# A change to a kernel

A Trainium2 kernel in Tile. Each change is traced through the code before it is run; then its result is given, and at the end why.

## The inputs

From the reference program:

~~~python
D_MODEL = 1024
BATCH = 1
SEQ = 1024
DEPTH = 1
SSM_D_INNER = D_MODEL
SSM_HEAD_DIM = 64
SSM_HEADS = SSM_D_INNER // SSM_HEAD_DIM
SSM_GROUPS = 4
SSM_D_STATE = 128
SSM_CONV = 4
SSM_CHUNK = 128
SSM_CONV_DIM = SSM_D_INNER + 2 * SSM_GROUPS * SSM_D_STATE
SB_HEAD_DIM = 128
SB_HEADS = 4
SB_QBLK = 128
NSA_HEAD_DIM = 64
NSA_Q_HEADS = 8
NSA_KV_HEADS = 2
CMP_STRIDE = 16
CMP_LEN = 2 * CMP_STRIDE
SEL_BLOCK = 64
N_SEL = 8
WINDOW = 512
NSA_QBLK = 32
D_FF = 11 * D_MODEL // 4
FFN_CONV = 3
NORM_EPS = 1e-6
NEG = -1e30
BIG = 1e30
IN_SPLIT_SIZES = (SSM_D_INNER, SSM_CONV_DIM, SSM_HEADS, 3 * SB_HEADS * SB_HEAD_DIM,
                  NSA_Q_HEADS * NSA_HEAD_DIM, 6 * NSA_KV_HEADS * NSA_HEAD_DIM, 3 * NSA_Q_HEADS, 3 * D_MODEL)
D_IN = sum(IN_SPLIT_SIZES)
kernel_name = "hybrid_ssd_stickbreak_nsa_block"
~~~

The reference program's inputs, by name, type and shape:

~~~text
x: float32 [1, 1024, 1024]
pre_mix_norm: float32 [1, 1024]
w_in: float32 [1, 1024, 9000]
ssm_conv_w: float32 [1, 4, 2048]
ssm_conv_b: float32 [1, 2048]
ssm_dt_bias: float32 [1, 16]
ssm_a_log: float32 [1, 16]
ssm_d: float32 [1, 16]
ssm_norm: float32 [1, 1024]
cmp_pos_k: float32 [1, 32, 64]
cmp_w1_k: float32 [1, 2048, 64]
cmp_w2_k: float32 [1, 64, 64]
cmp_pos_v: float32 [1, 32, 64]
cmp_w1_v: float32 [1, 2048, 64]
cmp_w2_v: float32 [1, 64, 64]
w_br_ssm: float32 [1, 1024, 1024]
w_br_sb: float32 [1, 512, 1024]
w_br_nsa: float32 [1, 512, 1024]
w_out: float32 [1, 1024, 1024]
post_mix_norm: float32 [1, 1024]
pre_ffn_norm: float32 [1, 1024]
ffn_w_up: float32 [1, 1024, 5632]
ffn_conv_w: float32 [1, 3, 5632]
ffn_conv_b: float32 [1, 5632]
ffn_w_down: float32 [1, 2816, 1024]
post_ffn_norm: float32 [1, 1024]
~~~

## The kernel

This version passes the check below. Parts that the changes do not touch are left out, as marked.

~~~python
import itertools
from contextlib import ExitStack, nullcontext
import numpy as np
import concourse.bass as bass
import concourse.tile as tile
from concourse import mybir
from concourse._compat import with_exitstack
F32 = mybir.dt.float32
R32 = mybir.dt.float32r
BF = mybir.dt.bfloat16
AF = mybir.ActivationFunctionType
OP = mybir.AluOpType
# ... lines 13 to 15 left out
T = 1024
# ... lines 17 to 75 left out
    def units(w, cols, width=128):
        w = w[:, cols]
        k = w.shape[0] // 128
        u = w.shape[1] // width
        return np.ascontiguousarray(
            w.reshape(k, 128, u, width).transpose(2, 1, 0, 3).reshape(u, 128, k * width))
    def per_channel(v):
        v = v.reshape(-1, v.shape[-1] // 128, 128) if v.ndim > 1 else v.reshape(1, -1, 128)
        return v.transpose(2, 1, 0).reshape(128, -1)
    g = {k: np.asarray(v) for k, v in a.items()}
    x = g.pop("x")[0]
    g = {k: v[0] for k, v in g.items()}
    w = g["w_in"]
    ar = np.arange
    XB, SB, NQ, NK, NG, MG, DT = 1024, 3088, 4624, 5136, 5904, 5928, 3072
    cols = [NK + ar(128), NK + 128 + ar(128)]
    for h in range(4):
        cols += [SB + 512 * s + 128 * h + ar(128) for s in range(3)]
    for q in range(4):
        cols += [XB + 256 * q + ar(256), XB + 1024 + 128 * q + ar(128), XB + 1536 + 128 * q + ar(128),
                 256 * q + ar(256)]
    cols += [MG + ar(3072)]
    wfm = units(w, np.concatenate(cols))
    tm = np.concatenate([NQ + ar(512), NK + 256 + ar(128), NK + 512 + ar(128), NK + 384 + ar(128),
                         NK + 640 + ar(128), DT + ar(16), NG + ar(24)])
    out = {}
    for i, (c0, c1) in enumerate(TM_CHUNKS):
        u = w[:, tm[c0:c1]].reshape(4, 2, 128, c1 - c0).transpose(0, 2, 1, 3)
        out[f"wtm{i}"] = np.ascontiguousarray(u.reshape(4, 128, 2 * (c1 - c0)))
    xorder = np.concatenate([np.r_[2 * q:2 * q + 2, 8 + q, 12 + q] for q in range(4)])
    ch = (xorder[:, None] * 128 + ar(128)).reshape(-1)
    forder = np.stack([ar(NFF), NFF + ar(NFF)], 1).reshape(-1)
    fch = (forder[:, None] * 128 + ar(128)).reshape(-1)
    pv = np.concatenate([
        per_channel(g["pre_mix_norm"]), per_channel(g["pre_ffn_norm"]), per_channel(g["ssm_norm"]),
        per_channel(np.repeat(g["ssm_d"], 64)), per_channel(g["ssm_conv_w"][:, ch]),
        per_channel(g["ssm_conv_b"][ch]), per_channel(g["ffn_conv_w"][:, fch]),
        per_channel(g["ffn_conv_b"][fch]), per_channel(g["post_mix_norm"]),
        per_channel(g["post_ffn_norm"])], axis=1)
    assert pv.shape == (128, PV_N)
    up = g["ffn_w_up"]
    dn = g["ffn_w_down"]
    dns = [units(dn[c * 128:(c + n) * 128], ar(DM)) for c, n in DOWN]
    dns7 = [np.ascontiguousarray(dn[c * 128:(c + 4) * 128].reshape(2, 2, 128, 2, 2, 2, 128)
                                 .transpose(3, 5, 2, 1, 4, 0, 6).reshape(2, 2, 128, 1024)) for c in DOWN7]
    out.update(
        xT=np.ascontiguousarray(x.T), wfm=wfm, pv=np.ascontiguousarray(pv),
        hv=np.ascontiguousarray(np.stack([g["ssm_dt_bias"], g["ssm_a_log"]])),
        pos=np.ascontiguousarray(np.tile(np.stack([g["cmp_pos_k"], g["cmp_pos_v"]]).transpose(2, 0, 1), (2, 1, 1))
                                 .reshape(128, 64)),
        w1=np.ascontiguousarray(np.stack([g["cmp_w1_k"], g["cmp_w1_v"]]).reshape(2, 16, 2, 64, 64)
                                .transpose(0, 2, 3, 1, 4).reshape(2, 128, 1024)),
        w2=np.ascontiguousarray(np.stack([g["cmp_w2_k"], g["cmp_w2_v"]])),
        wb_ssm=units(g["w_br_ssm"], ar(DM)), wb_sb=units(g["w_br_sb"], ar(DM)),
        wb_nsa=units(g["w_br_nsa"], ar(DM)), wo=units(g["w_out"], ar(DM)),
        wup=units(up, fch), **{f"wdn{i}": d for i, d in enumerate(dns)},
        **{f"wds{i}": d for i, d in enumerate(dns7)})
    return out
TM_CHUNKS = [(0, 256), (256, 512), (512, 768), (768, 1064)]
DOWN7 = [6, 10, 14, 18]
DOWN = [(0, 2), (2, 4)]
LAST = [(0, 512), (512, 768), (768, 1024)]
START_GATES = 1
N_GATES = 12
SB_GATES = (12, 14, 16, 18, 22, 24)
SB_LATE = 24
SB_BACK = 3
NSA_FILL = (2, 0)
NSA_SLOTS = 10
NSA_START = 13
NSA_LAG = 3
NSA_EARLY = 0
NSA_AHEAD = 3, 2
NSA_SWITCH = (10, 2)
MM_LAG = 3
SB_FILL = (2.2, 2.2, 2.2, 2)
SSD_AT = (0, 1, 8, 9)
SSD_AHEAD = 6
SSD_FROM = 1
SSD_FILL = 2, 2
# ... lines 156 to 162 stand in the diff
U1_BUFS = 2
SNAPS = 6
OSQ = 6
ORDER7 = (1, 2, 6, 7, 5, 4, 3)
N_FIRST = 4
SB_SLO = 1
SB_WLO = 0
O_POOL = (0, 2)
H_POOL = (0, 1, 3, 5)
T_POOL = (range(8), (0, 1, 2))
T_AT = 3
@with_exitstack
def trunk(ctx: ExitStack, tc: tile.TileContext, A: dict, outT: bass.AP, dbg=None):
    nc = tc.nc
    act = nc.scalar.activation
    V, P = nc.vector, nc.gpsimd
    in_order = [False]
    def pe(f):
        def g(*a, **k):
            i = f(*a, **k)
            return tc.keep_in_program_order(i) if in_order[0] else i
        return g
    mm, tr = pe(nc.tensor.matmul), pe(nc.tensor.transpose)
    def fl(ap):
        return ap.bitcast(F32)
    cp = ctx.enter_context(tc.tile_pool(name="const", reuse_waits="tile", bufs=1))
    dram = ctx.enter_context(tc.tile_pool(name="scratch", reuse_waits="tile", bufs=1, space=DRAM))
    wp = ctx.enter_context(tc.tile_pool(name="w", reuse_waits="tile", bufs=1))
    TABLE = "natural_log_exp_and_others"
    nc.scalar.preload_act_table_set(TABLE)
    mixers = ExitStack()
    tp = mixers.enter_context(tc.tile_pool(name="tables", side="right", reuse_waits="tile", bufs=1))
    tab = tp.tile([128, C_N], F32, name="tab")
    pv = cp.tile([128, PV_N], F32, name="pv")
    ones = cp.tile([128, 128], F32, name="ones")
    V.memset(ones, 1.0)
    eps = cp.tile([128, 1], F32, name="eps")
    V.memset(eps, EPS)
    ident = cp.tile([128, 128], F32, name="ident")
    tri_i = tab[:, C_TI:C_TI + 128]
    rtab = tp.tile([128, 256], R32, name="rtab")
    tri_s_r, neg_tri_r = [rtab[:, 128 * i:128 * (i + 1)] for i in range(2)]
    sb_mask = tab[:, C_SM:C_SM + 256]
    def rsqrt_mean(r, v, ps, n):
        act(r, ps, AF.Ln, scale=1.0 / n, bias=eps)
        V.tensor_scalar(v, ps, 1.0 / n, EPS, op0=OP.mult, op1=OP.add)
        act(r, r, AF.Exp, scale=-0.5)
        V.tensor_tensor(v, v, r, op=OP.mult)
        V.scalar_tensor_tensor(v, v, -0.5, r, op0=OP.mult, op1=OP.mult)
        return V.scalar_tensor_tensor(r, v, 1.5, r, op0=OP.add, op1=OP.mult)
    def sigmoid(dst, src):
        act(dst, src, AF.Exp, scale=-1.0)
        act(dst, dst, AF.Ln, bias=1.0)
        act(dst, dst, AF.Exp, scale=-1.0)
    def pvc(base, i, n=1):
        return pv[:, base + i:base + i + n]
    scr = {}
    def scratch(name, shape):
        scr[name] = dram.tile(shape, F32, name=name, tag=name)
        return scr[name]
    y_d = scratch("y_d", [16 * 128, T])
    yl_d = scratch("yl_d", [4 * 128, T])
    g_d = scratch("g_d", [24 * 128, T])
    x1_d = scratch("x1_d", [DM, T])
    if dbg is not None:
        dbg.update(scr)
    def load_w(src, n, tiles=None, raw=None):
        if raw is None:
            raw = wp.tile([128, n], F32, name="wraw", bufs=2)
        nc.sync.dma_start(raw, src)
        hi, lo = tiles or (wp.tile([128, n], R32, name="whi", bufs=2), wp.tile([128, n], R32, name="wlo", bufs=2))
        act(hi, raw, AF.Copy)
        w = n if tiles else 256
        for c in range(0, n, w):
            s = slice(c, c + w)
            (V if tiles else P).tensor_tensor(lo[:, s], raw[:, s], fl(hi[:, s]), op=OP.subtract)
        return hi, lo
    def fm_unit(pool, w, rhs, nk, halves=(0, 1)):
        hi, lo = w
        out = []
        for h in halves:
            ps = pool.tile([128, 512], F32, name="dense", tag="dense")
            for k in range(nk):
                s = slice(k * 128, (k + 1) * 128)
                for a, b in ((hi, 0), (hi, 1), (lo, 0)):
                    mm(ps, a[:, s], rhs(k, h)[b], start=k == 0 and a is hi and b == 0, stop=k == nk - 1 and a is lo)
            out.append(ps)
        return out
    def half_unit(pool, w, rhs, nk, h, out):
        ps = pool.tile([128, 512], F32, name="dense", tag="dense")
        out.append(ps)
        hi, lo = w
        for k in range(nk):
            s = slice(k * 128, (k + 1) * 128)
            for a, b in ((hi, 0), (hi, 1), (lo, 0)):
                mm(ps, a[:, s], rhs(k, h)[b], start=k == 0 and a is hi and b == 0, stop=k == nk - 1 and a is lo)
            yield
    def hs(h):
        return slice(h * 512, (h + 1) * 512)
    def conv(o, h, ps, taps, bias, halo):
        n = len(taps) - 1
        act(o, ps, AF.Identity, bias=bias, scale=taps[0])
        if h == 0:
            V.tensor_copy(halo[:, :n], ps[:, 512 - n:])
        for d in range(1, n + 1):
            V.scalar_tensor_tensor(o[:, d:], ps[:, :512 - d], taps[d], o[:, d:], op0=OP.mult, op1=OP.add)
            if h == 1:
                V.scalar_tensor_tensor(o[:, :d], halo[:, n - d:n], taps[d], o[:, :d], op0=OP.mult, op1=OP.add)
    st1 = ctx.enter_context(ExitStack())
    hx = ExitStack()
    hp = hx.enter_context(tc.tile_pool(name="hT", reuse_waits="tile", bufs=1))
    h_hi = hp.tile([128, 8, T], R32, name="h_hi")
    h_lo = hp.tile([128, 8, T], R32, name="h_lo")
    psd = st1.enter_context(tc.tile_pool(name="psd", reuse_waits="tile", bufs=2, space=PSUM))
    psa = st1.enter_context(tc.tile_pool(name="psa", reuse_waits="tile", bufs=1, space=PSUM))
    def h_rhs(k, h):
        s = slice(h * 512, (h + 1) * 512)
        return h_hi[:, k, s], h_lo[:, k, s]
    PS_BUFS = dict(s=2, t=2, o=1, b=1)
    def ps_(tag, dt=F32):
        return psa.tile([128, 512], dt, name="ps_" + tag, tag=tag, bufs=PS_BUFS[tag])
    def ps_s():
        return ps_("s")
    def ps_t():
        return ps_("t")
    def ps_o():
        return ps_("o")
    def ps_b(dt=F32):
        return ps_("b", dt)
    def ps_tb():
# ... lines 293 to 315 stand in the diff
        s = slice((k % 2) * n, (k % 2 + 1) * n)
        ts = slice(t * 128, (t + 1) * 128)
# ... lines 318 to 324 stand in the diff
    nc.scalar.dma_start(pv, A["pv"])
    nc.scalar.dma_start(ident, A["c_tab"][:, 0:128])
    for h in range(2):
        for k in range(8):
            x = x_t(F32)
            nc.sync.dma_start(x, A["xT"][k * 128:(k + 1) * 128, hs(h)])
            xs[h].append(x)
            if h == 0 and k in (1, 3, 5):
                tm0.append(tm_part(0, k // 2 + 1, V, tmw))
    nc.sync.dma_start(tab, A["c_tab"][:, 128:])
    V.tensor_copy(rtab, tab[:, C_TS:C_TS + 256])
    factor = []
    def first_half(h, tiles):
        ss = n1p.tile([128, 512], F32, name="ss", bufs=2)
        for k in range(8):
            x, hi = xs[h][k], h_hi[:, k, hs(h)]
            act(hi, x, AF.Copy, scale=pre[:, k:k + 1])
            V.scalar_tensor_tensor(h_lo[:, k, hs(h)], x, pre[:, k:k + 1], fl(hi), op0=OP.mult, op1=OP.subtract)
            if k == 0:
                act(ss, x, AF.Square)
            else:
                sq = n1p.tile([128, 512], F32, name="sq", bufs=2)
# ... lines 347 to 352 stand in the diff
                for m, ps in enumerate(pss):
                    tm_products(ps, 0, tm0, 4 * h + n + m, k)
            yield pss
        yield ss
    def ps_d():
        return psd.tile([128, 512], F32, name="dense", tag="dense")
    def norm(h, ss):
        ps = ps_d()
        for n in range(4):
            mm(ps[:, n:n + 1], ss[:, n * 128:(n + 1) * 128], ones[:, 0:1], start=True, stop=True)
        rt, rq = [n1p.tile([128, 4], F32, name=f"r{n}", bufs=2) for n in "tq"]
        factor.append(rsqrt_mean(rt, ps[:, 4:8], ps[:, 0:4], DM))
        V.tensor_scalar(rq, rt, 0.125, None, op0=OP.mult)
        rb = n1p.tile([128, 4, 128], F32, name="rb")
        act(rb, rt[:, :, None].to_broadcast([128, 4, 128]), AF.Copy)
        r = ps_b()
        for n in range(4):
# ... lines 370 to 376 stand in the diff
        for k in range(8):
# ... lines 378 to 384 stand in the diff
        for n, ps in enumerate(itertools.chain(*pss)):
# ... lines 386 to 399 stand in the diff
        for h in range(2):
            ps, = fm_unit(psd, w, h_rhs, 8, halves=(h,))
            evict(h, ps)
            yield
    def fine_steps(u, evict):
        w = load_w(A["wfm"][u], 1024)
        for h in range(2):
            out = []
            yield from half_unit(psd, w, h_rhs, 8, h, out)
            evict(h, out[0])
    class Fill:
        def __init__(self, *gens):
            self.g = itertools.chain(*gens)
        def take(self, n):
            for _ in itertools.islice(self.g, n):
                pass
        def rest(self):
            for _ in self.g:
                pass
    turn = [0]
    def weights7(wx, src0, src1, n):
        raws = []
        for m, src in enumerate((src0, src1)):
            raw = (wx if turn[0] % 3 == 2 else wp).tile([128, 1024], F32, name="wraw", bufs=1 + (turn[0] % 3 < 2))[:, :2 * n]
            turn[0] += 1
            nc.sync.dma_start(raw, src)
            raws.append(raw)
        a11, a12, a21, a22 = [r[:, s] for r in raws for s in (slice(0, n), slice(n, 2 * n))]
        whi, wlo = [wp.tile([128, 1024], R32, name=f"w{x}", bufs=2)[:, :2 * n] for x in ("hi", "lo")]
        ahi, alo = [wx.tile([128, 512], R32, name=f"a{x}", bufs=1)[:, :n] for x in ("hi", "lo")]
        act(whi, raws[0], AF.Copy)
        P.tensor_tensor(wlo, raws[0], fl(whi), op=OP.subtract)
        f31, f24 = [wx.tile([128, 1024], F32, name=f"uf{x}", bufs=1)[:, :2 * n] for x in range(2)]
        (h31, l31), (h24, l24) = [[wx.tile([128, 1024], R32, name=f"u{x}")[:, :2 * n] for x in ("hi", "lo")]
                                  for _ in range(2)]
        u3, u1, u2, u4 = [x[:, s] for x in (f31, f24) for s in (slice(0, n), slice(n, 2 * n))]
        P.tensor_tensor(u1, a21, a22, op=OP.add)
        P.tensor_tensor(u2, u1, a11, op=OP.add)
        P.tensor_tensor(u4, u2, a12, op=OP.add)
        act(h24, f24, AF.Copy)
        P.tensor_tensor(l24, f24, fl(h24), op=OP.subtract)
        P.tensor_tensor(u3, a11, a21, op=OP.add)
        act(h31, f31, AF.Copy)
        P.tensor_tensor(l31, f31, fl(h31), op=OP.subtract)
        act(ahi, a22, AF.Copy)
        P.tensor_tensor(alo, a22, fl(ahi), op=OP.subtract)
        lo, up = slice(0, n), slice(n, 2 * n)
        return {1: (whi[:, lo], wlo[:, lo]), 2: (whi[:, up], wlo[:, up]), 3: (h24[:, up], l24[:, up]),
                4: (ahi, alo), 5: (h31[:, up], l31[:, up]), 6: (h24[:, lo], l24[:, lo]), 7: (h31[:, lo], l31[:, lo])}
    def product(ps, w, rhs, q, first):
        hi, lo = w[q]
        for k, b in enumerate(rhs[q]):
            s = slice(k * 128, (k + 1) * 128)
            for n, (x, y) in enumerate(((hi, b[0]), (hi, b[1]), (lo, b[0]))):
                mm(ps, x[:, s], y, start=first and k == 0 and n == 0, stop=k == len(rhs[q]) - 1 and n == 2,
                   skip_group_check=True)
    def combos(b11, b12, b21, b22, eng):
        eng.tensor_tensor(b22, b12, b22, op=OP.subtract)
        eng.tensor_tensor(b12, b11, b12, op=OP.subtract)
        eng.tensor_tensor(b11, b22, b11, op=OP.subtract)
        eng.tensor_tensor(b21, b11, b21, op=OP.add)
    gp = hx.enter_context(tc.tile_pool(name="gp", reuse_waits="tile", bufs=2))
    def gates(j0, j1, steps=unit_steps):
        for j in range(j0, j1):
            def evict(h, ps):
                e = gp.tile([128, 512], F32, name="gate_e")
                sigmoid(e, ps)
                nc.sync.dma_start(g_d[j * 128:(j + 1) * 128, hs(h)], e)
# ... lines 468 to 475 stand in the diff
            combos(*b, V)
            for q, n, h in ((1, 0, 0), (2, 4, 0), (3, 4, 1)):
                rhs[q][k] = h_rhs(k + n, h)
            for q, t in zip((6, 5, 4, 7), b):
                rhs[q][k] = t
        for q in (6, 7, 5, 4):
            for k in range(4):
                t, hi, lo = rhs[q][k], x_t(), x_t()
                act(hi, t, AF.Copy)
                V.tensor_tensor(lo, t, fl(hi), op=OP.subtract)
                rhs[q][k] = hi, lo
        Fill(gates(0, START_GATES)).rest()
        def snap(ps):
            t = x_t(F32)
            act(t, ps, AF.Copy)
            return t
        for q, m in itertools.product(range(4), (0, 2, 1)):
            u0 = 6 * q + 2 * m
            halos = [ev.tile([128, 4], F32, name="halo", bufs=4) for _ in range(2)]
            def evict(n, h, ps):
                o = ev.tile([128, 512], F32, name="o")
                if m < 2:
                    cu = q * 4 + 2 * m + n
                    conv(o, h, ps, [pvc(PV_CW, 4 * cu + 3 - d) for d in range(4)], pvc(PV_CB, cu), halos[n])
                act(o, o if m < 2 else ps, AF.Silu)
                nc.sync.dma_start(s_d[(u0 + n) * 128:(u0 + n + 1) * 128, hs(h)], o)
            w = weights7(wx, A["wfm"][U_SSM + u0], A["wfm"][U_SSM + u0 + 1], 512)
            x, y, z, v = ps_d(), ps_s(), ps_t(), (ps_o, ps_b)[m % 2]()
            product(x, w, rhs, 1, True)
            s1 = snap(x)
            product(y, w, rhs, 2, True)
            V.tensor_tensor(y, y, s1, op=OP.add)
            evict(0, 0, y)
            product(x, w, rhs, 6, False)
            s2 = snap(x)
            product(z, w, rhs, 7, True)
            product(x, w, rhs, 5, False)
            s3 = snap(x)
            product(v, w, rhs, 4, True)
            V.tensor_tensor(s2, z, s2, op=OP.subtract)
            V.tensor_tensor(v, v, s2, op=OP.add)
            evict(1, 0, v)
            V.tensor_tensor(z, z, s3, op=OP.subtract)
            evict(1, 1, z)
            product(x, w, rhs, 3, False)
            evict(0, 1, x)
    ssm_units()
    tc.keep_in_program_order(nc.scalar.preload_act_table_set(TABLE))
    early.close()
    both = ExitStack()
    keep = both.enter_context(tc.tile_pool(name="keep", side="right", reuse_waits="tile", bufs=1))
    dte = keep.tile([128, 2, 8, 16], F32, name="dte")
    dta = keep.tile([128, 8, 16], F32, name="dta")
    acu = keep.tile([128, 8, 16], F32, name="acu")
    eac = keep.tile([128, 8, 16], F32, name="eac")
    eend = keep.tile([128, 8, 16], F32, name="eend")
    ac_d = dram.tile([3, 8, 16, 128], BF, name="ac_d", tag="ac_d")
    sel = keep.tile([24, 8], BF, name="sel")
    V.tensor_tensor(sel, ident[0:24, 0:8], ident[0:24, 8:16], op=OP.add)
    V.tensor_tensor(sel, sel, ident[0:24, 16:24], op=OP.add)
    ident_b = keep.tile([128, 128], BF, name="ident_b")
    V.tensor_copy(ident_b, ident)
    mask_d = keep.tile([128, 128], BF, name="mask_d")
    V.tensor_copy(mask_d, tab[:, C_MD:C_MD + 128])
    nsa = ExitStack()
    nsa_stage(nc, tc, nsa, locals())
    nsa.close()
    hd = both.enter_context(tc.tile_pool(name="sb_ssd", side="right", reuse_waits="tile", bufs=2))
    def row_t(dt=F32):
        return hd.tile([128, 512], dt, name="row", bufs=26)
    def ssm_rows(q, ns, row=row_t, halves=(0, 1)):
        for h, n in itertools.product(halves, ns):
            r = ssm[q].setdefault(n, [])
            assert len(r) == h
            r.append(row())
            nc.sync.dma_start(r[h], s_d[(6 * q + n) * 128:(6 * q + n + 1) * 128, hs(h)])
    ssm = [{} for _ in range(4)]
    sb = ExitStack()
    sb_stage(nc, tc, sb, locals())
    sb.close()
    hx.close()
    st2 = ExitStack()
    lop = st2.enter_context(tc.tile_pool(name="lo", reuse_waits="tile", bufs=1))
    third = both.enter_context(tc.tile_pool(name="third", side="right", reuse_waits="tile", bufs=2))
    def third_t(dt=F32):
        return third.tile([128, 512], dt, name="third", bufs=16)
    def lo_t(dt=R32):
        return lop.tile([128, 512], dt, name="lo", bufs=16)
# ... lines 564 to 572 left out
def nsa_stage(nc, tc, es, env):
    E = L(env)
    A, act, V, P, mm, tr, fl = E.A, E.act, E.V, E.P, E.mm, E.tr, E.fl
    ident, ps_s, ps_t, ps_o, ps_b, ps_tb = E.ident, E.ps_s, E.ps_t, E.ps_o, E.ps_b, E.ps_tb
    kp = es.enter_context(tc.tile_pool(name="nsa_k", reuse_waits="tile", bufs=1))
    V_hi = kp.tile([128, 8, 2, 2, 65], R32, name="V_hi")
    V_lo = kp.tile([128, 8, 2, 2, 65], R32, name="V_lo")
# ... lines 580 to 595 left out
    tmw = start.enter_context(tc.tile_pool(name="tm_w2", side="right", reuse_waits="tile", bufs=1))
    early = ExitStack()
    wk = early.enter_context(tc.tile_pool(name="nsa_w", side="right", reuse_waits="tile", bufs=1))
    ks_ = ExitStack()
    kt = ks_.enter_context(tc.tile_pool(name="nsa_kt", side="right", reuse_waits="tile", bufs=1))
# ... lines 601 to 611 left out
    ck = ck_.enter_context(tc.tile_pool(name="cmp", reuse_waits="tile", bufs=1))
# ... lines 613 to 615 left out
    for s in range(2):
# ... lines 617 to 622 left out
        def evict(h, ps):
            for b, g, q in itertools.product(range(2), range(2), range(2)):
# ... lines 625 to 627 left out
        for _ in E.unit_steps(E.U_CMP + s, evict):
# ... lines 629 to 636 left out
        pt = ps_b()
# ... lines 638 to 642 left out
        pk = ps_b()
# ... lines 644 to 655 left out
    kg = es.enter_context(tc.tile_pool(name="nsa_kg", reuse_waits="tile", bufs=1))
    K1 = [kg.tile([128, T], R32, name=f"K1_{a}") for a in range(2)]
    K2 = [kg.tile([128, T], R32, name=f"K2_{a}") for a in range(2)]
    kx_ = ExitStack()
    kx = kx_.enter_context(tc.tile_pool(name="nsa_kx", reuse_waits="tile", bufs=1))
# ... lines 661 to 665 left out
    def keys(g):
        for a in range(2):
            k1, k2 = (K1[a], K2[a]) if g == 0 else (kx.tile([64, T], R32, name="k1"), kx.tile([128, T], R32, name="k2"))
            for c in range(2):
                p = ps_s()
# ... lines 671 to 685 left out
    E.token_major(2, E.load_tm(2, tmw), ev_keys)
# ... lines 687 to 690 left out
    E.token_major(3, E.load_tm(3, tmw), ev_values)
# ... lines 692 to 707 left out
    early.close()
    start.close()
    wk = es.enter_context(tc.tile_pool(name="nsa_q", reuse_waits="tile", bufs=2))
# ... lines 711 to 713 left out
    def compressed(g, i):
# ... lines 715 to 719 left out
        pq = ps_b()
# ... lines 721 to 725 left out
        ps = pq[:, 256:]
# ... lines 727 to 732 left out
        V.tensor_tensor(ps, ps, bias, op=OP.add)
# ... lines 734 to 762 left out
        pt = ps_b()
# ... lines 764 to 776 left out
        Q1 = wk.tile([128, 512], R32, name="Q1", bufs=4)
        Q2 = wk.tile([128, 512], R32, name="Q2", bufs=4)
        p1 = ps_b()
# ... lines 780 to 786 left out
        p2 = ps_b(BF)
# ... lines 788 to 791 left out
    def maxima(g, i):
# ... lines 793 to 796 left out
        for h in range(4):
            for a in range(2):
                lo, hi = k0s[a] * 128, (i + 1) * 128
                parts = [(lo, hi)] if hi - lo <= 512 else [(lo, lo + (hi - lo) // 256 * 128),
                                                          (lo + (hi - lo) // 256 * 128, hi)]
                for n, (c0, c1) in enumerate(parts):
                    pm = ps_t()
# ... lines 804 to 814 left out
        pz = ps_t()
        p3 = pz[:, :256].bitcast(BF)
        m = pz[:, 256:264].rearrange("p (h a) -> p h a", a=2)
        V.tensor_reduce(m, mx, axis=AX, op=OP.max)
# ... lines 819 to 827 left out
    def attend():
        run = []
        def score(g, i, a, kb):
            Q1, Q2, _ = res[g, i]
            pz = ps_s()
# ... lines 833 to 843 left out
            hi = wk.tile([128, 512], R32, name="wT_hi", bufs=W_BUFS[1])
            lo = wk.tile([128, 512], R32, name="wT_lo", bufs=W_BUFS[2])
# ... lines 846 to 849 left out
        def value(w, g, i, a, kb):
# ... lines 851 to 857 left out
            if kb == i:
                oT = wk.tile([128, 512], F32, name="oT", bufs=2)
                act(oT[:65], po[0][:65], AF.Copy)
                later.append((1, lambda: merge(oT, g, i, a)))
        def merge(oT, g, i, a):
            y = res[g, i][2]
            pb = ps_s()
# ... lines 865 to 867 left out
            f = wk.tile([128, 4], F32, name="of")
# ... lines 869 to 872 left out
            if a == 1:
                later.append((2, lambda: finish(g, i, y)))
        def finish(g, i, y):
            pt = ps_s()
# ... lines 877 to 884 left out
        while True:
# ... lines 886 to 888 left out
            wait.append(b and (score(*b), *b))
# ... lines 890 to 900 left out
    next(att)
    slot = [0]
    class Stream:
        def __init__(self, make, ok):
            self.make, self.ok, self.g, self.done, self.at = make, ok, None, 0, 0
        def step(self, n, m=0):
# ... lines 907 to 910 left out
            if next(self.g, 0) == 0:
# ... lines 912 to 919 left out
    for n in range(-2, 17):
# ... lines 921 to 925 left out
        slots = NSA_START if n < 0 else NSA_LAG + 6 if n == 16 else max(NSA_SLOTS - (n in (8, 9)), nb + (nb in (10, 11)))
        it = iter(blocks)
        blocks = [next(it) if (m + 1) * nb // slots > m * nb // slots else None for m in range(slots)]
# ... lines 929 to 931 left out
        for m, b in enumerate(blocks):
# ... lines 933 to 941 left out
            next(att)
# ... lines 943 to 950 left out
    ps = ps_b()
# ... lines 952 to 971 left out
def sb_stage(nc, tc, es, env):
    E = L(env)
    A, act, V, P, mm, tr, fl = E.A, E.act, E.V, E.P, E.mm, E.tr, E.fl
    ident, ps_s, ps_t, ps_o, ps_b = E.ident, E.ps_s, E.ps_t, E.ps_o, E.ps_b
    row_t = E.row_t
    wks = [es.enter_context(tc.tile_pool(name=f"sb_w{c}", reuse_waits="tile", bufs=2)) for c in range(2)]
    def project(h, res):
        res.extend([row_t(R32) for _ in range(2)] for _ in range(6))
# ... lines 980 to 996 left out
            pt = E.psd.tile([128, 512], F32, name="dense", tag="dense")
# ... lines 998 to 1002 left out
        for n, ev in enumerate((ev_q, ev_k, ev_v)):
            yield from E.fine_steps(E.U_SB + 3 * h + n, ev)
    def chain(h, c, ps_z, ps_out, q_hi, q_lo, k_hi, k_lo, v_hi, v_lo):
# ... lines 1006 to 1034 left out
        def carry(kb):
# ... lines 1036 to 1041 left out
            s_hi = tl("s_hi", R32)
            s_lo = tl("s_lo", R32)
# ... lines 1044 to 1047 left out
        def value(kb):
# ... lines 1049 to 1053 left out
            w_hi = tl("w_hi", R32)
            w_lo = tl("w_lo", R32)
# ... lines 1056 to 1060 left out
            last.append(i)
# ... lines 1062 to 1066 left out
        y_hi, y_lo = tl("w_hi", R32), tl("w_lo", R32)
        act(y_hi, po, AF.Copy)
        V.tensor_tensor(y_lo, po, fl(y_hi), op=OP.subtract)
# ... lines 1070 to 1072 left out
    def attend(h, fill, late, *qkv):
        gens = [chain(h, 1, ps_s, ps_o, *qkv), chain(h, 0, ps_t, ps_b, *qkv)]
        n = m = i = 0
        while gens:
            for x in list(gens):
                if len(gens) == 2 and x is gens[1] and n % 2:
                    continue
                if next(x, 0) == 0:
# ... lines 1081 to 1103 left out
def ssd_stage(nc, tc, es, env):
    E = L(env)
    A, act, V, P, mm, tr, fl = E.A, E.act, E.V, E.P, E.mm, E.tr, E.fl
    ident, ps_s, ps_t, ps_o, ps_b, pvc = E.ident, E.ps_s, E.ps_t, E.ps_o, E.ps_b, E.pvc
    y1p = es.enter_context(tc.tile_pool(name="ssd_y1", reuse_waits="tile", bufs=1))
    wk = es.enter_context(tc.tile_pool(name="ssd_w", reuse_waits="tile", bufs=2))
    yb = [es.enter_context(tc.tile_pool(name="ssd_y0", reuse_waits="tile", bufs=1)), y1p]
# ... lines 1111 to 1116 left out
    def scan(q, x0, x1, B, C):
        xs = x0, x1
        first_ce = ce_t()
        states = []
        hs = slice(4 * q, 4 * q + 4)
        ac = acs[q]
        def front(c):
# ... lines 1124 to 1131 left out
            act_marks.append(act(df, df, AF.Exp, scale=-1.0))
# ... lines 1133 to 1137 left out
            pt = ps_t()
            for n in range(2):
                tr(pt[:, n * 128:(n + 1) * 128], xs[n][h][:, cs], ident)
            tr(pt[:, 256:384], B[h][:, cs], ident)
            mm(pt[:, 384:512], B[h][:, cs], C[h][:, cs], start=True, stop=True)
            if c == 0:
                states.append(wk.tile([128, 4, 64], F32, name="state"))
# ... lines 1145 to 1148 left out
            V.tensor_tensor(xd, pt[:, None, :256].rearrange("p a (h d) -> p a h d", h=4).to_broadcast([128, 2, 4, 64]),
                            E.dte[:, :, c, hs, None].to_broadcast([128, 2, 4, 64]), op=OP.mult)
            dve_marks.append(V.tensor_tensor(dec, dec, Bc[:, 1:2, :].to_broadcast([128, 4, 128]), op=OP.mult))
            return c, h, cs, xd, dec, ce, Bc
        def back(c, h, cs, xd, W, ce, Bc):
            state = states[0]
            sf = state.rearrange("p h d -> p (h d)")
            bank = (ps_o if q % 2 else ps_b)()
# ... lines 1157 to 1162 left out
            if c < 7:
# ... lines 1164 to 1168 left out
                else:
                    P.tensor_tensor(state, state, E.eend[:, c, hs, None].to_broadcast([128, 4, 64]), op=OP.mult)
                    V.tensor_tensor(sf, sf, pst, op=OP.add)
            for n in range(2):
                x = xs[n][h][:, cs]
                V.scalar_tensor_tensor(x, x, pvc(PV_D, 2 * q + n), bank[:, n * 128:(n + 1) * 128],
                                       op0=OP.mult, op1=OP.add)
        def norm(h):
            zs = [held[q][n][h] for n in (4, 5)]
            for n, z in enumerate(zs):
                (V if h and q > 1 else P).tensor_tensor(xs[n][h], xs[n][h], z, op=OP.mult)
                act(z, xs[n][h], AF.Square)
            V.tensor_tensor(zs[0], zs[0], zs[1], op=OP.add)
            later.append([SSD_LATE[0], sums, h, zs])
        def sums(h, zs):
            ps = ps_t()
# ... lines 1185 to 1190 left out
            later.append([SSD_LATE[1], out, h, zs, ps])
        def out(h, zs, ps):
# ... lines 1193 to 1195 left out
            for n, z in enumerate(zs):
                V.scalar_tensor_tensor(z, xs[n][h], pvc(PV_SSM, 2 * q + n), ps, op0=OP.mult, op1=OP.mult)
                hi, lo = [(E.third_t if q % 2 else E.row_t)(R32) for _ in range(2)]
# ... lines 1199 to 1225 left out
    def fetch(k0, h):
        out = []
        for k in range(4):
            hi, lo = [yb[h].tile([128, 512], R32, name="y", bufs=8) for n in range(2)]
            loaded.append(nc.sync.dma_start(fl(lo), E.y_d[(k0 + k) * 128:(k0 + k + 1) * 128, E.hs(h)]))
            out.append((hi, lo))
        return out
    def split(ys):
        for hi, lo in ys:
# ... lines 1235 to 1237 left out
    def sb_rows(h):
        out = []
        for k in range(4):
            hi, lo = [yb[h].tile([128, 512], R32, name="y", bufs=8) for n in range(2)]
            for t, d, k0 in ((hi, E.y_d, 8), (lo, E.yl_d, 0)):
                loaded.append(nc.sync.dma_start(fl(t), d[(k0 + k) * 128:(k0 + k + 1) * 128, E.hs(h)]))
            out.append((hi, lo))
        return out
    class Bank:
        def tile(self, *a, **k):
            return ps_s()
    def two_units(br, j0):
        raw = E.wp.tile([128, 1024], F32, name="wraw", bufs=2)
        hi, lo = [E.wp.tile([128, 1024], R32, name=f"w{n}", bufs=2) for n in ("hi", "lo")]
        for m in range(2):
            nc.sync.dma_start(raw[:, E.hs(m)], A["wb_nsa" if br == 2 else "wb_sb"][j0 + m])
        act(hi, raw, AF.Copy)
        for c in range(0, 1024, 256):
            s = slice(c, c + 256)
            P.tensor_tensor(lo[:, s], raw[:, s], fl(hi[:, s]), op=OP.subtract)
        return hi, lo
    def branches(ys):
        pairs = [(br, j0) for br in (2, 1) for j0 in range(0, 8, 2)]
        parts = [(0, 0), (1, 0), (0, 1), (1, 1)] + [(n, h) for n in range(2, 8) for h in range(2)]
        order = [(pairs[n][0], pairs[n][1] + m, h) for n, h in parts for m in range(2)]
        order += [(0, j, 0) for j in range(4)]
        es = []
        def gate_rows():
            if order:
                br, j, h = order.pop(0)
                e = E.row_t()
                es.append((e, nc.sync.dma_start(e, E.g_d[(br * 8 + j) * 128:(br * 8 + j + 1) * 128, E.hs(h)])))
# ... lines 1270 to 1272 left out
        ws = {0: two_units(*pairs[0])}
        for n, h in parts:
            br, j0 = pairs[n]
            if n + 1 not in ws:
                ws[n + 1] = two_units(*pairs[n + 1]) if n < 7 else E.load_w(A["wb_ssm"][0], 1024)
            for m in range(2):
# ... lines 1279 to 1282 left out
                yield from E.half_unit(Bank(), [x[:, E.hs(m)] for x in ws[n]], lambda k, _: ys[br, h][k], 4, h, out)
# ... lines 1284 to 1291 left out
        def evict(j):
# ... lines 1293 to 1298 left out
        for j, k in enumerate((6, 4)):
            w = ws[8] if j == 0 else E.load_w(A["wb_ssm"][j], 1024)
            gens.append(E.half_unit(Bank(), w, lambda k, h: E.ys[k, h], 8, 0, outs[j]))
            yield from itertools.islice(gens[j], k)
        for j, g in enumerate(gens):
            yield from g
            evict(j)
        for j in range(2, 4):
# ... lines 1307 to 1309 left out
            evict(j)
    held = E.ssm
# ... lines 1312 to 1323 left out
    while n == 0 or any(gens):
# ... lines 1325 to 1328 left out
        for q, at in enumerate(SSD_AT):
# ... lines 1330 to 1333 left out
            if gens[q]:
                for m in range(1 + (n > at)):
                    with ExitStack() as behind:
# ... lines 1337 to 1339 left out
                        ended = next(gens[q], 0) == 0
# ... lines 1341 to 1353 left out
def tail_stage(nc, tc, es, env):
    E = L(env)
    A, act, V, P, mm, tr, fl, pvc = E.A, E.act, E.V, E.P, E.mm, E.tr, E.fl, E.pvc
    load_w, fm_unit = E.load_w, E.fm_unit
    mp = es.enter_context(tc.tile_pool(name="hi", reuse_waits="tile", bufs=1))
    def hi_t(dt=R32):
        return mp.tile([128, 512], dt, name="hi", bufs=16)
    lo_t = E.lo_t
    mix, h2 = {}, {}
    hs = E.hs
    br = ExitStack()
    bt = br.enter_context(tc.tile_pool(name="br", reuse_waits="tile", bufs=4))
    E.st1.close()
    psd = es.enter_context(tc.tile_pool(name="psd2", reuse_waits="tile", bufs=6, space=PSUM))
    psn = es.enter_context(tc.tile_pool(name="psn", reuse_waits="tile", bufs=2, space=PSUM))
    order = [(j, 0) for j in range(4)] + [(j, 1) for j in (2, 3, 0, 1)]
    order += [(j0 + m, h) for j0 in (4, 6) for h in range(2) for m in range(2)]
    for j, h in order:
        if h == 0 and j in E.begun:
            e = E.part[h, j]
        else:
            e = bt.tile([128, 512], F32, name="ge")
            nc.sync.dma_start(e, E.g_d[j * 128:(j + 1) * 128, hs(h)])
# ... lines 1377 to 1381 left out
        hi, lo = mix[h, j] = hi_t(), lo_t()
        act(hi, e, AF.Copy)
        V.tensor_tensor(lo, e, fl(hi), op=OP.subtract)
# ... lines 1385 to 1387 left out
    up_ = es.enter_context(tc.tile_pool(name="up", side="right", reuse_waits="tile", bufs=U_BUFS))
    op2 = es.enter_context(tc.tile_pool(name="o", reuse_waits="tile", bufs=1))
    def x_t(dt=R32):
        return op2.tile([128, 512], dt, name="x", bufs=26)
    op = ExitStack()
    ow = op.enter_context(tc.tile_pool(name="ow", reuse_waits="tile", bufs=2))
    rows, w_o = [], {}
    for h in range(2):
        o = [x_t(F32) for _ in range(8)]
        rows.append(o)
# ... lines 1398 to 1429 left out
        if h == 1:
            sums.append(psn.tile([128, 512], F32, name="psn", tag="psn"))
        for j in range(8):
            x = ow.tile([128, 512], F32, name="ox", bufs=8)
            nc.sync.dma_start(x, A["xT"][j * 128:(j + 1) * 128, hs(h)])
# ... lines 1435 to 1439 left out
            else:
                sq = ow.tile([128, 512], F32, name="osq", bufs=OSQ)
                act(sq, o[j], AF.Square)
                sqs.append(sq)
                sum_up(sqs, j)
            nc.sync.dma_start(E.x1_d[j * 128:(j + 1) * 128, hs(h)], o[j])
# ... lines 1446 to 1460 left out
    wx = wx_.enter_context(tc.tile_pool(name="wx", reuse_waits="tile", bufs=2))
    fw = es.enter_context(tc.tile_pool(name="ffn", side="right", reuse_waits="tile", bufs=1))
    def bank():
        return psd.tile([128, 512], F32, name="dense", tag="dense")
# ... lines 1465 to 1486 left out
    def gated(f, h, st):
        m = st[0, h]
        gate_marks.append(V.tensor_tensor(m, st["gelu", h], st[1, h], op=OP.mult))
        if not in_pairs(f):
            nc.sync.dma_start(m_d[f * 128:(f + 1) * 128, hs(h)], m)
# ... lines 1492 to 1500 left out
        if f % 2 and h:
            later.extend(combine(p, even[0], even[1], st[0, 0], m))
# ... lines 1503 to 1527 left out
    def early7(src0, src1):
        a11, a12, a21, a22 = [up_.tile([128, 512], F32, name="snap", bufs=SNAPS) for _ in range(4)]
        for t, src, h in ((a21, src1, 0), (a22, src1, 1), (a11, src0, 0), (a12, src0, 1)):
            nc.sync.dma_start(t, src[:, hs(h)])
        ahi, alo = [wx.tile([128, 512], R32, name=f"a{x}", bufs=1) for x in ("hi", "lo")]
        f31, f24 = [wx.tile([128, 1024], F32, name=f"uf{x}", bufs=1) for x in range(2)]
        (h31, l31), (h24, l24) = [[wx.tile([128, 1024], R32, name=f"u{x}") for x in ("hi", "lo")] for _ in range(2)]
        u3, u1, u2, u4 = [x[:, hs(h)] for x in (f31, f24) for h in range(2)]
        P.tensor_tensor(u1, a21, a22, op=OP.add)
        P.tensor_tensor(u2, u1, a11, op=OP.add)
        P.tensor_tensor(u4, u2, a12, op=OP.add)
        act(h24, f24, AF.Copy)
        P.tensor_tensor(l24, f24, fl(h24), op=OP.subtract)
        P.tensor_tensor(u3, a11, a21, op=OP.add)
        act(h31, f31, AF.Copy)
        P.tensor_tensor(l31, f31, fl(h31), op=OP.subtract)
        act(ahi, a22, AF.Copy)
        P.tensor_tensor(alo, a22, fl(ahi), op=OP.subtract)
        def rest():
            whi, wlo = [E.wp.tile([128, 1024], R32, name=f"w{x}", bufs=2) for x in ("hi", "lo")]
            for h, a in enumerate((a11, a12)):
                act(whi[:, hs(h)], a, AF.Copy)
                P.tensor_tensor(wlo[:, hs(h)], a, fl(whi[:, hs(h)]), op=OP.subtract)
            return {1: (whi[:, hs(0)], wlo[:, hs(0)]), 2: (whi[:, hs(1)], wlo[:, hs(1)]),
                    3: (h24[:, hs(1)], l24[:, hs(1)]), 4: (ahi, alo), 5: (h31[:, hs(1)], l31[:, hs(1)]),
                    6: (h24[:, hs(0)], l24[:, hs(0)]), 7: (h31[:, hs(0)], l31[:, hs(0)])}
        return rest
    def up_pair(f, rhs, between=None, w=None):
        st = {}
        w = w or E.weights7(wx, A["wup"][2 * f], A["wup"][2 * f + 1], 512)
# ... lines 1558 to 1562 left out
        V.tensor_tensor(y, y, s1, op=OP.add)
# ... lines 1564 to 1570 left out
        V.tensor_tensor(s2, z, s2, op=OP.subtract)
# ... lines 1572 to 1574 left out
        V.tensor_tensor(v, v, s2, op=OP.add)
        conv(2 * f + 1, 0, v, st)
        V.tensor_tensor(z, z, s3, op=OP.subtract)
# ... lines 1578 to 1592 left out
    parts = []
    for k in range(4):
# ... lines 1595 to 1605 left out
        parts += [(5, k, t1, hi_t), (4, k, t4, lo_t)]
    for q, k, t, place in sorted(parts, key=lambda x: (-x[0], x[1])):
# ... lines 1608 to 1612 left out
        hi, lo = hi_t(), lo_t()
        return split_to(hi, lo, src)
    def split_to(hi, lo, src, by_psum=False):
# ... lines 1616 to 1621 left out
        V.tensor_tensor(lo, whole, fl(hi), op=OP.subtract)
        return hi, lo
    def m_split(f, h):
        return split_in(m_d[f * 128:(f + 1) * 128, hs(h)])
# ... lines 1626 to 1635 left out
    def weights(c, d):
        return E.weights7(wx, A[f"wds{c}"][d, 0], A[f"wds{c}"][d, 1], 512)
# ... lines 1638 to 1661 left out
    def down_first(f0, nf, ms):
        n = nf * 128
        for j in range(8):
            raw = E.wp.tile([128, 1024], F32, name="wraw", bufs=2)[:, :n]
            nc.sync.dma_start(raw, A["wdn0"][j])
            hi, lo = [up_.tile([128, n], R32, name=f"f{x}", bufs=2) for x in ("hi", "lo")]
            act(hi, raw, AF.Copy)
            P.tensor_tensor(lo, raw, fl(hi), op=OP.subtract)
            pss = fm_unit(psd, (hi, lo), lambda k, h: ms[f0 + k, h], nf)
            for h, ps in enumerate(pss):
                a = x_t(F32)
                acc[h].append(a)
# ... lines 1674 to 1694 left out
    ws = []
    def w_split(j, place):
        ws.append(load_w(A[f"wdn{last}"][j], 512, place, up_.tile([128, 512], F32, name="snap", bufs=SNAPS)))
# ... lines 1698 to 1706 left out
    x1p = es.enter_context(tc.tile_pool(name="x1", reuse_waits="tile", bufs=1))
    x1s = [x1p.tile([128, 8, 512], F32, name=f"x1_{h}") for h in range(2)]
    with tc.issue_after(late.ins):
        for h in range(2):
            nc.sync.dma_start(x1s[h], E.x1_d[:, hs(h)].rearrange("(a p) t -> p a t", p=128))
# ... lines 1712 to 1714 left out
        ps, r = [psn.tile([128, 512], F32, name="psn", tag="psn") for _ in range(2)]
# ... lines 1716 to 1725 left out
        ps = ps[:, :W]
        v = up_.tile([128, 512], F32, name="u1", bufs=U1_BUFS)[:, :W]
        act(v, ps, AF.Identity, scale=1.0 / DM, bias=E.eps)
        act(ps, ps, AF.Ln, scale=1.0 / DM, bias=E.eps)
        act(ps, ps, AF.Exp, scale=-0.5)
        V.tensor_tensor(v, v, ps, op=OP.mult)
        V.scalar_tensor_tensor(v, v, -0.5, ps, op0=OP.mult, op1=OP.mult)
        V.scalar_tensor_tensor(ps, v, 1.5, ps, op0=OP.add, op1=OP.mult)
# ... lines 1734 to 1743 left out
    for s0, s1 in LAST:
# ... lines 1745 to 1755 left out
        for j in range(8):
            ps = bank()
            hi, lo = ws[j]
# ... lines 1759 to 1766 left out
            if wide or j > 0:
                sq = up_.tile([128, 512], F32, name="snap", bufs=SNAPS)
                act(sq[:, :W], a, AF.Square)
                if wide:
                    sqs.append(sq)
# ... lines 1772 to 1782 left out
def kernel(**inputs):
# ... lines 1784 to 1788 left out
    A = {k: nc.dram_tensor("in_" + k, v.shape, mybir.dt.from_np(v.dtype), kind="ExternalInput").ap()
# ... lines 1790 to 1795 left out
~~~

## The check

Each version is built for the chip and then run in the instruction-level simulator with its race detector on. The run must end, and the outputs must be finite and agree with the reference within bounds. A version can fail by a data race, a semaphore race, a deadlock, NaN or inf, wrong values, a read of memory that it has not written, or a refusal by the build. The simulator fills memory that was never written with NaN and refuses most reads of bytes that still belong to an earlier tile. Tile gives a tile its slot at its first write; tiles of one tag take their slots in the order in which the code first writes them, while other ready work may be reordered; a deadlock over slots is found when the kernel is built.

## Change 1, to the kernel above

~~~diff
--- before.py
+++ after.py
@@ -156,7 +156,10 @@
 SSD_LATE = 1, 0
 SSD_ROWS = {3: [(2, range(4), (0,))], 5: [(3, range(4), (0,))], 7: [(2, range(4), (1,)), (3, range(4), (1,))],
             11: [(2, (4, 5), (0,)), (3, (4, 5), (0,))], 14: [(2, (4, 5), (1,)), (3, (4, 5), (1,))]}
-X_BUFS = 36
+X_FIRST = 16
+X_LAST = 20
+TM_FIRST = 6
+H_LO_POOL = (), (3, 7)
 W_BUFS = (3, 4, 4)
 U_BUFS = 4
 U0_BUFS = 6
@@ -293,23 +296,28 @@
         return ps_("t", BF)
     early = ExitStack()
     xp = early.enter_context(tc.tile_pool(name="xt", side="right", reuse_waits="tile", bufs=1))
+    wx0 = early.enter_context(tc.tile_pool(name="wx0", side="right", reuse_waits="tile", bufs=2))
+    ev = early.enter_context(tc.tile_pool(name="ev", side="right", reuse_waits="tile", bufs=2))
+    x_pools, x_turn = [(xp, X_FIRST)], itertools.count()
     def x_t(dt=R32):
-        return xp.tile([128, 512], dt, name="x", bufs=X_BUFS)
+        pool, n = x_pools[next(x_turn) % (X_FIRST + X_LAST) >= X_FIRST]
+        return pool.tile([128, 512], dt, name="x", bufs=n)
     start = ExitStack()
     tmw = start.enter_context(tc.tile_pool(name="tm_w", side="right", reuse_waits="tile", bufs=1))
     n1 = ExitStack()
     n1p = n1.enter_context(tc.tile_pool(name="n1", side="right", reuse_waits="tile", bufs=1))
     def tm_part(ci, p, eng, tmw, queue=nc.sync):
         n = 2 * (TM_CHUNKS[ci][1] - TM_CHUNKS[ci][0])
-        raw = tmw.tile([128, 592], F32, name="traw", bufs=2)[:, :n]
+        w, bufs = (512, TM_FIRST) if ci < 2 else (592, 4)
+        raw = tmw.tile([128, w], F32, name="traw", bufs=2)[:, :n]
         queue.dma_start(raw, A[f"wtm{ci}"][p])
-        hi = tmw.tile([128, 592], R32, name="thi", bufs=4)[:, :n]
-        lo = tmw.tile([128, 592], R32, name="tlo", bufs=4)[:, :n]
+        hi = tmw.tile([128, w], R32, name="thi", bufs=bufs)[:, :n]
+        lo = tmw.tile([128, w], R32, name="tlo", bufs=bufs)[:, :n]
         act(hi, raw, AF.Copy)
         eng.tensor_tensor(lo, raw, fl(hi), op=OP.subtract)
         return hi, lo
-    def load_tm(ci, pool):
-        return [tm_part(ci, p, P, pool) for p in range(4)]
+    def load_tm(ci, pool, parts=range(4)):
+        return [tm_part(ci, p, P, pool) for p in parts]
     def tm_products(ps, ci, ws, t, k):
         n = TM_CHUNKS[ci][1] - TM_CHUNKS[ci][0]
         hi, lo = ws[k // 2]
@@ -318,7 +326,7 @@
         for m, (a, b) in enumerate(((h_hi, hi), (h_hi, lo), (h_lo, hi))):
             mm(ps[:, :n], a[:, k, ts], b[:, s], start=k == 0 and m == 0, stop=k == 7 and m == 2)
     q_d = scratch("q_d", [2, 8, 128, 256])
-    xs, tm0 = [[], []], []
+    xs, tm0, tm1 = [[], []], [], []
     pre = cp.tile([128, 8], F32, name="pre")
     nc.scalar.dma_start(pre, A["pv"][:, PV_PRE:PV_PRE + 8])
     tm0.append(tm_part(0, 0, V, tmw, nc.scalar))
@@ -347,6 +355,8 @@
                 act(sq, x, AF.Square)
                 with tc.issue_after(factor[0].ins) if h == 1 and k >= 3 else nullcontext():
                     V.tensor_tensor(ss, ss, sq, op=OP.add)
+        if h == 1:
+            tm1.extend(load_tm(1, tmw, range(TM_FIRST - 4)))
         for n in range(0, 4, len(tiles[0])):
             pss = [f() for f in tiles[n // len(tiles[0])]]
             for k in range(8):
@@ -370,7 +380,7 @@
             tr(r[:, n * 128:(n + 1) * 128], rb[:, n, :], ident)
         return rq, r
     def q_out(ci, t, ps, scale):
-        q = tmw.tile([128, 256], F32, name="q_out", bufs=2)
+        q = tmw.tile([128, 256], F32, name="q_out", bufs=4)
         act(q, ps[:, :256], AF.Copy, scale=scale)
         nc.scalar.dma_start(q_d[ci, t], q)
     def normalise(h, r):
@@ -378,7 +388,7 @@
             x = xs[h][k]
             V.scalar_tensor_tensor(x, x, pvc(PV_PRE, k), r, op0=OP.mult, op1=OP.mult)
             act(h_hi[:, k, hs(h)], x, AF.Copy)
-            (P if k % 2 else V).tensor_tensor(h_lo[:, k, hs(h)], x, fl(h_hi[:, k, hs(h)]), op=OP.subtract)
+            (P if k in H_LO_POOL[h] else V).tensor_tensor(h_lo[:, k, hs(h)], x, fl(h_hi[:, k, hs(h)]), op=OP.subtract)
     for h, tiles in ((0, [[ps_s, ps_s, ps_t, ps_t]]), (1, [[ps_o, ps_d], [ps_s, ps_s]])):
         *pss, ss = first_half(h, tiles)
         rq, r = norm(h, ss)
@@ -386,14 +396,15 @@
             q_out(0, 4 * h + n, ps, rq[:, n:n + 1])
         normalise(h, r)
     n1.close()
-    def token_major(ci, ws, evict):
+    def token_major(ci, ws, evict, banks=(ps_t, ps_s) * 4):
         for t in range(8):
-            ps = (ps_t, ps_s)[t % 2]()
+            ps = banks[t]()
             for k in range(8):
                 tm_products(ps, ci, ws, t, k)
             evict(t, ps)
-    token_major(1, load_tm(1, tmw), lambda t, ps: q_out(1, t, ps, 0.125))
+    token_major(1, tm1 + load_tm(1, tmw, range(TM_FIRST - 4, 4)), lambda t, ps: q_out(1, t, ps, 0.125), (ps_t, ps_t, ps_b, ps_t, ps_s, ps_t, ps_s, ps_t))
     start.close()
+    x_pools.append((early.enter_context(tc.tile_pool(name="xu", side="right", reuse_waits="tile", bufs=1)), X_LAST))
     U_CMP, U_SB, U_SSM, U_GATE = 0, 2, 14, 38
     def unit_steps(u, evict):
         w = load_w(A["wfm"][u], 1024)
@@ -468,8 +479,7 @@
             yield from steps(U_GATE + j, evict)
     s_d = scratch("s_d", [24 * 128, T])
     def ssm_units():
-        wx = early.enter_context(tc.tile_pool(name="wx0", side="right", reuse_waits="tile", bufs=2))
-        ev = early.enter_context(tc.tile_pool(name="ev", side="right", reuse_waits="tile", bufs=2))
+        wx = wx0
         rhs = {q: [None] * 4 for q in range(1, 8)}
         for k in range(4):
             b = [xs[h][k + n] for n in (0, 4) for h in range(2)]
~~~

### Trace

1. The diff, hunk by hunk.
 - Constants: `X_BUFS = 36` becomes `X_FIRST = 16` and `X_LAST = 20`. `TM_FIRST = 6` and `H_LO_POOL` are new.
 - Pools `wx0` and `ev` open early, before `tm_w` and `n1`. `x_t` picks a pool by a running count. `tm_part` gets width 512 and 6 buffers when `ci < 2`, else 592 and 4. `load_tm` takes `parts`.
 - `tm1` list added. Two parts of chunk 1 are loaded inside `first_half(1, ...)`.
 - `q_out` goes from 2 to 4 buffers. The engine of the `h_lo` subtraction changes by half.
 - `token_major` takes a bank list. Chunk 1 uses t, t, b, t, s, t, s, t.
 - After `start.close()` a pool `xu` of 20 slots is appended to `x_pools`.
 - `ssm_units` takes `wx = wx0` and the outer `ev`.

2. Pool nesting and space. On the right side the order is `xt`, `wx0`, `ev`, `tm_w`, `n1`. `n1` closes, then `start` closes, then `xu` opens, so the stack order holds.
 Early peak above the constants: `xt` 32 KiB, `wx0` 32 (one `wraw` 4, `ahi`+`alo` 4, two `uf` 8, `uhi`+`ulo` at two buffers 16), `ev` about 4, `tm_w` 4 + 12 + 12 + 4 = 32, `n1` about 10. That is about 110 KiB beside `hT` and `w`.
 In the SSM phase the x tiles take 32 + 40 = 72 KiB, plus 32 and 4, which is 108. The old version had 72 + 32 + 4 and also `gp`, 4 KiB. The early phase runs before `gp` opens, so it stays about 2 KiB under a total that the old version already holds. No space refusal follows.

3. Weight parts. Chunks 0 and 1 are 256 columns wide, so `n = 512` and `w = 512` is exact. For chunk 3, n = 2·296 = 592, which takes the 592 branch.
 `thi`/`tlo`: tm0 uses 4 slots and tm1 parts 0 and 1 use slots 5 and 6. Parts 2 and 3 wait for two tm0 parts, whose last readers are the h = 1 products of `first_half`. Those products need x tiles and banks, none of which waits for tm1 parts 2 and 3. No cycle here.
 Do the added ACT copies and Pool subtractions read written bytes? `raw` is filled by its DMA just before, and `load_tm` passes `P` with SBUF operands only, which GpSimd may access.

4. `H_LO_POOL = (), (3, 7)`. For h = 0 every subtraction goes to `V`, for h = 1 only k = 3 and 7 go to `P`. Operands are SBUF tiles `h_lo`, `x`, `h_hi`; none is in PSUM. The operand tiles are the same as before, and Tile generates the semaphores. Nothing comes of it.

5. Banks of `token_major(1, ...)`. `ps_b` at t = 2 needs the single "b" bank, held by `r` of `norm(1)`. Its last reader is `normalise(1, r)`, which comes before `token_major(1, ...)` in the code and reads none of its products. At t = 0, 1 and 3 "t" has two slots; the third use waits for `q_out` of t = 0, which needs a `q_out` slot freed by its DMA. This closes: `act(q, ps[:, :256], ...)` is the only reader and depends on nothing later. Every banks entry is called as `banks[t]()`, eight entries for eight trips.

6. `x_t` early trips. `x_pools[next(x_turn) % (X_FIRST + X_LAST) >= X_FIRST]`: the loads of `xs` are 2·8 = 16 calls, turns 0 to 15, all below 16, so index 0, `xt`. No other call appears before the append, so index 1 is not reached while the list has one entry. No index error.

7. `x_t` in the split loop of `ssm_units`: `for q in (6, 7, 5, 4): for k in range(4): ... hi, lo = rhs[q][k], x_t(), x_t()`. These are 32 calls, turns 16 to 47.
 - Turns 16 to 35 (q6, q7, and q5 k = 0, 1) go to `xu` and fill all 20 slots.
 - Turns 36 to 47 (q5 k = 2, 3 and q4) give 0 to 11 modulo 36, so `xt`. By turn 36 the sources of q6, q7 and q5 k = 0, 1 are spent, which frees 10 of 16 slots. Each later pair takes 2 and releases 1: used 12, and before the last pair 10 are used with 15 freed. So the split itself finishes.
 After it, `xu` holds 20 tiles and `xt` holds 12, with 4 slots free.

8. How long do those tiles live? `rhs[q][k] = hi, lo` keeps them, and every one of the 12 trips of `for q, m in itertools.product(range(4), (0, 2, 1))` runs `product(... rhs, 6 ...)`, 7, 5 and 4. A tile's release depends on all its accessors, so none of the 32 is released before the twelfth trip's products.

9. Snaps: `t = x_t(F32)`, three per trip, turns 48 to 83.
 - Trip 1: turns 48, 49, 50 give 12, 13, 14: `xt`, three free slots.
 - Trip 2: `s1` is turn 51, giving 15: `xt`, the fourth slot. `s2` is turn 52, giving 16: `>= X_FIRST` is true, so `xu`.
 `xu` has no free slot, since all 20 hold q6, q7 and two q5 pairs. Could another tile in `xu` retire first? Only turns 16 to 35 were ever placed there, and all are read in trips 2 to 12.

10. Does the wait close into a cycle? `s2 = snap(x)` in trip 2 reads bank `x` after product 6. Next `product(x, w, rhs, 5, False)` writes the same bank, so it must follow that read. The q5 k = 0 and 1 tiles in `xu` are read by this product and by later trips. The snap waits for a slot, the slot waits for products of trip 12, and those depend on trip 2's snap through the bank `x`, through `V.tensor_tensor(s2, z, s2, op=OP.subtract)`, and through the in-order first writes of the tag. The cycle holds on every schedule.
 In the old version one tag of 36 slots held 32 operand tiles and left 4 for any snap; here the 4 spare slots are all in `xt`, while turns 52 to 71 are forced to `xu`.

11. Remaining places. Reusing `ev` and `wx0` names in `ssm_units` is sound: `wx = wx0` and `ev` are both defined in `trunk` and live until `early.close()`. The `halo` and `o` tags are unchanged.

12. Weighing. Space, banks, weight parts and engine moves yield no fault. The fifth snap, in the second trip of `ssm_units`, should find a pool whose 20 slots are held by operands needed until the last trip. The forecast is a slot deadlock that the build reports, before any simulation can show data faults.

Verdict before the run: it deadlocks (chance of passing: 3 in 100).

### Result

The version deadlocked.

~~~text
DeadlockException: Deadlock detected!
Tile x_1202 (needed by I-1203, InstActivation from kernel.py::500) is waiting for a slot of tag 'x' (without tag= or offset=, a tile's tag is its name) of pool 'xu' (bufs=20); all of that tag's slots are held by x_833, x_834, x_837, x_838, x_841, x_842, x_845, x_846, x_849, x_850, x_853, x_854, x_857, x_858, x_861, x_862, x_865, x_866, x_869, x_870.
Tile uhi_1282 (needed by I-1287, InstActivation from kernel.py::450) is waiting for a slot of tag 'uhi' (without tag= or offset=, a tile's tag is its name) of pool 'wx0' (bufs=2); all of that tag's slots are held by uhi_1142, uhi_1144.
Tile wraw_1594 (needed by I-1595, InstDMACopy from kernel.py::436) is waiting for a slot of tag 'wraw' (without tag= or offset=, a tile's tag is its name) of pool 'w' (bufs=2); all of that tag's slots are held by wraw_1430, wraw_1432.
Tile uf0_1440 (needed by I-1446, InstTensorTensor from kernel.py::447) is waiting for a slot of tag 'uf0' (without tag= or offset=, a tile's tag is its name) of pool 'wx0' (bufs=1); all of that tag's slots are held by uf0_1278.
Tile wraw_1732 (needed by I-1733, InstDMACopy from kernel.py::436) is waiting for a slot of tag 'wraw' (without tag= or offset=, a tile's tag is its name) of pool 'wx0' (bufs=1); all of that tag's slots are held by wraw_1592.
Tile dense_1456 (needed by I-1460, InstMatmult from kernel.py::185) is waiting for a slot of tag 'dense' (without tag= or offset=, a tile's tag is its name) of pool 'psd' (bufs=2); all of that tag's slots are held by dense_1156, dense_1294.
Tile ps_o_1459 (needed by I-1535, InstMatmult from kernel.py::185) is waiting for a slot of tag 'o' of pool 'psa' (bufs=1); all of that tag's slots are held by ps_o_1159.
Tile ps_s_1619 (needed by I-1636, InstMatmult from kernel.py::185) is waiting for a slot of tag 's' of pool 'psa' (bufs=2); all of that tag's slots are held by ps_s_1295, ps_s_1457.
[cut]
~~~

## Trying a fix

Steps 7 to 10 found this fault: x_1202, written by I-1203 at line 500, is trip 2's `s2` in `snap`, turn 52, and x_833 to x_870 are the 20 operand tiles in `xu`. Snaps must draw on the four spare slots of `xt`.

~~~diff
--- before.py
+++ after.py
@@ -497,5 +497,5 @@
         Fill(gates(0, START_GATES)).rest()
         def snap(ps):
-            t = x_t(F32)
+            t = xp.tile([128, 512], F32, name="x", bufs=X_FIRST)
             act(t, ps, AF.Copy)
             return t
~~~

After the split, `xt` holds 12 operand tiles, which leaves four slots. A trip takes three snaps, and each is last read within its own trip, so the tag keeps moving as with 36 slots. `x_t` now stops at turn 47, so `xu` gets exactly its 20 tiles. No pool grows. The risk left is a fault that the deadlock hid, in the early pools or in a later stage; the cut message cannot exclude one. Chance of passing: 88 in 100.

The patched version passed the check.

The run confirms that the slot cycle is gone and that no fault hid behind it in the simulator; the patched version was not run on a chip. The patch cures the fault for the check. It adds no order that the split pools do not need, and keeps the early pools, the bank list and `H_LO_POOL`. It gives up only snaps in `xu`. No hunk was tested alone.

## Why change 1 failed

The deciding rule, that a tile waits for a free slot of its own pool and tag, comes from the message; the counts come from the code. In the earlier passing kernel the snaps shared one tag of 36 slots, 32 of them held, so any spare slot served.

On a chip. The build stops while the instructions are being ordered, so no program exists and nothing reaches a chip.

The trace in hindsight. Steps 7 to 10 decided it and hold, and step 9 named the exact tile, the fifth snap.

The message settles that the `xu` operands were still held when `s2` asked. Lines left out did not carry the verdict.

To carry over. When one tile tag is split over two pools by a running count, list which calls land in each pool, before and after the count wraps, and check that every later tile finds in its pool a free slot or one whose holder can be released without waiting for that tile.
